# A change to a kernel

A Trainium2 kernel in raw Bass. Each change is traced through the code before it is run; then its result is given, and at the end why.

## The inputs

From the reference program:

~~~python
D_MODEL = 1024
BATCH = 1
SEQ = 128
DEPTH = 1
DEC_BATCH = 1
DEC_SEQ = 512
PAST_LEN = 256
GRID_W = 64
N_HEADS = 8
HEAD_DIM = 64
V_HEAD_DIM = 2 * HEAD_DIM
Q_WIDTH = N_HEADS * 2 * HEAD_DIM
ATTN_WIDTH = N_HEADS * V_HEAD_DIM
ROPE_AXIS_DIM = HEAD_DIM // 2
ROPE_BASE = 10000.0
Q_BLOCK = 128
CHUNK = 128
GMLP_WIDTH = D_MODEL
N_GMLP_GROUPS = 8
GMLP_GROUP_DIM = GMLP_WIDTH // N_GMLP_GROUPS
N_EXPERTS = 16
EC_CAPACITY_FACTOR = 2
D_EXPERT = 2048
IN_WIDTH = 2 * Q_WIDTH + ATTN_WIDTH + 2 * GMLP_WIDTH + 2 * D_MODEL
EPS = 1e-6
kernel_name = "hybrid_diffattn_gmlp_ecmoe_prefix_step"
_drawn_inputs = setup_inputs
def setup_inputs(seed: int = 0) -> dict:
    key = jax.random.key(seed)
    ks = jax.random.split(key, 32)
    f32 = jnp.float32
    nrm = lambda k, shape, s: jax.random.normal(k, shape, f32) * s
    D = D_MODEL
    return {
        'x_prompt': nrm(ks[0], (BATCH, SEQ, D), 1.0),
        'x_sample': nrm(ks[1], (DEC_BATCH, DEC_SEQ, D), 1.0),
        'cache_k': nrm(ks[2], (DEC_BATCH, DEPTH, PAST_LEN, N_HEADS, 2, HEAD_DIM), 1.0),
        'cache_v': nrm(ks[3], (DEC_BATCH, DEPTH, PAST_LEN, N_HEADS, V_HEAD_DIM), 1.0),
        'c': nrm(ks[4], (DEC_BATCH, D), 1.0),
        'c_ctx': nrm(ks[5], (D,), 1.0),
        'w_ada': nrm(ks[6], (DEPTH, D, 6 * D), D ** -0.5),
        'b_ada': nrm(ks[7], (DEPTH, 6 * D), 0.02),
        'norm1_g': 1.0 + nrm(ks[8], (DEPTH, D), 0.02),
        'norm2_g': 1.0 + nrm(ks[9], (DEPTH, D), 0.02),
        'w_in': nrm(ks[10], (DEPTH, D, IN_WIDTH), D ** -0.5),
        'q_norm_g': 1.0 + nrm(ks[11], (DEPTH, HEAD_DIM), 0.02),
        'k_norm_g': 1.0 + nrm(ks[12], (DEPTH, HEAD_DIM), 0.02),
        'lambda_q1': nrm(ks[13], (DEPTH, HEAD_DIM), 0.1),
        'lambda_k1': nrm(ks[14], (DEPTH, HEAD_DIM), 0.1),
        'lambda_q2': nrm(ks[15], (DEPTH, HEAD_DIM), 0.1),
        'lambda_k2': nrm(ks[16], (DEPTH, HEAD_DIM), 0.1),
        'subln_g': 1.0 + nrm(ks[17], (DEPTH, V_HEAD_DIM), 0.02),
        'gmlp_ln_g': 1.0 + nrm(ks[18], (DEPTH, GMLP_WIDTH), 0.02),
        'gmlp_ln_b': nrm(ks[19], (DEPTH, GMLP_WIDTH), 0.02),
        'w_spatial': nrm(ks[20], (DEPTH, N_GMLP_GROUPS, CHUNK, CHUNK), CHUNK ** -0.5),
        'b_spatial': 1.0 + nrm(ks[21], (DEPTH, N_GMLP_GROUPS, CHUNK), 0.02),
        'w_out': nrm(ks[22], (DEPTH, D, D), D ** -0.5),
        'w_router': nrm(ks[23], (DEPTH, D, N_EXPERTS), D ** -0.5),
        'w_gate_e': nrm(ks[24], (DEPTH, N_EXPERTS, D, D_EXPERT), D ** -0.5),
        'w_up_e': nrm(ks[25], (DEPTH, N_EXPERTS, D, D_EXPERT), D ** -0.5),
        'w_down_e': nrm(ks[26], (DEPTH, N_EXPERTS, D_EXPERT, D), D_EXPERT ** -0.5),
    }
def setup_inputs(seed=0):
    import zlib
    import numpy as np
    out = dict(_drawn_inputs(seed))
    spreads = {}
    factors = {'norm1_g': 3.367,
     'norm2_g': 2.952,
     'q_norm_g': 8.0,
     'k_norm_g': 3.112,
     'lambda_q1': 4.781,
     'lambda_k1': 5.044,
     'lambda_q2': 4.768,
     'lambda_k2': 4.994,
     'subln_g': 3.882,
     'gmlp_ln_g': 5.567,
     'gmlp_ln_b': 5.296,
     'b_spatial': 4.607}
    for name, (base, spread) in spreads.items():
        noise = np.random.default_rng([zlib.crc32(name.encode()), seed]).standard_normal(out[name].shape)
        drawn = base * np.exp(spread * noise) if base else spread * noise
        out[name] = __import__('jax').numpy.asarray(drawn.astype(out[name].dtype))
    for name, factor in factors.items():
        out[name] = (out[name] * factor).astype(out[name].dtype)
    return out
~~~

## The kernel

This version passes the check below. Parts that the changes do not touch are left out, as marked.

~~~python
from contextlib import ExitStack
import numpy as np
import concourse.bass as bass
from concourse import mybir
F32 = mybir.dt.float32
F32R = mybir.dt.float32r
U32 = mybir.dt.uint32
ALU = mybir.AluOpType
ACT = mybir.ActivationFunctionType
AX = mybir.AxisListType
P = 128
D = 1024
KT = D // P
LAT = 512
CTX = 128
NL = LAT // P
NT = NL + CTX // P
TOK = LAT + CTX
# ... lines 19 to 21 left out
HD = 64
VD = 128
G = 8
# ... lines 25 to 30 left out
EPS = 1e-6
LAMBDA_INIT = 0.8 - 0.6
CW = 512
CK = 4
NRAW = 3
NRAWX = 3
NRAWE = NRAW + NRAWX
# ... lines 38 to 49 stand in the diff
GATES = [4, 5, 10, 11]
# ... lines 51 to 57 stand in the diff
    before = [m for m in range(n) if RAW_SLOT[m] == RAW_SLOT[n]]
    return before[-1] if before else None
def is_in(kind):
    return kind in COLUMN
def amid(b):
    return b > 4 and b < NB and BLOCKS[b][0] == "ada"
# ... lines 64 to 68 left out
def split_slot(n):
    return SPLIT_SLOT[SPLIT_AT[n]]
def split_before(n):
    before = [m for m in SPLIT[:SPLIT_AT[n]] if split_slot(m) == split_slot(n)]
# ... lines 73 to 75 left out
    for b, (kind, j) in enumerate(BLOCKS[:FIRST_B]):
# ... lines 77 to 81 left out
PIECES = piece_plan()
# ... lines 83 to 90 stand in the diff
STAGE_AT = {s: n for n, s in enumerate(STAGED)}
NSTAGE = 3
# ... lines 93 to 115 left out
TRANSPOSED = [group_qk(0, g) for g in range(GROUPS_QK)]
# ... lines 117 to 145 left out
ORDER = [NL] + list(range(NL))
PLACE = {t: p for p, t in enumerate(ORDER)}
def second_halves():
    first = ORDER[0]
    steps = [("C", 0), ("N", first, 0), ("W", first, 1), ("X", first, 0), ("X", ORDER[1], 0), ("N", first, 1), ("R", first)]
    for p in range(1, NT):
        t, before = ORDER[p], ORDER[p - 1]
# ... lines 153 to 160 left out
    last = ORDER[-1]
# ... lines 162 to 181 left out
    half = HD // 4
# ... lines 183 to 191 left out
    rope = np.stack([a.reshape(NT, P, HD).transpose(1, 0, 2) for a in (cos, sin)], axis=1)
    ident = np.eye(P, dtype=np.float32)
    hilo = np.zeros((P, 2), np.float32)
    for strip in range(4):
        hilo[32 * strip:32 * strip + 2] = np.eye(2, dtype=np.float32)
    pick = np.zeros((P, 12, 2), np.float32)
    for a in range(12):
        pick[a, a] = 1.0
    return {"rope": rope.reshape(P, -1), "ident": ident, "hilo": hilo, "pick": pick.reshape(P, -1)}
def trunk_program(nc, A, O_y, O_ys, O_k, O_v):
    def scratch(name, shape):
        return nc.dram_tensor(name, shape, F32, kind="Internal").ap()
# ... lines 204 to 213 left out
    x_c = A["x_prompt"].rearrange("b p d -> p b d")
# ... lines 215 to 223 left out
    def chunk_source(n):
        kind, j = BLOCKS[n // 2]
        w = {"ada": w_ada, "wo": w_out}.get(kind, w_in)
        c = (COLUMN.get(kind, 0) + j) * CW
        r = (n % 2) * CK * P
        return w[r:r + CK * P, c:c + CW].rearrange("(k p) n -> p k n", p=P)
# ... lines 230 to 234 left out
        half, q = (i - 16) // 4, (i - 16) % 4
# ... lines 236 to 239 left out
    at = [base]
    def place(name, shape, dt=F32, offset=None):
        size = 4 * int(np.prod(shape[1:]))
        o = at[0] if offset is None else offset
        assert o + size <= end, (name, o + size - end)
        if offset is None:
            at[0] += (size + 31) // 32 * 32
        return nc.alloc_sbuf_tensor_at(name, list(shape), dt, offset=o)
# ... lines 248 to 253 stand in the diff
    LOW = at[0]
    ident = place("ident_sb", [P, P])
    cols = place("cols", [P, NROWS])
    mcol = place("mcol", [P, 4, KT, 2])
    amp1 = place("amp1", [P, KT, 2])
    amp2 = place("amp2", [P, KT, 2])
    var = place("var", [P, 40])
    root = place("root", [P, 40])
    rstd = place("rstd", [P, 40])
    newton = place("newton", [P, 40])
    lam = place("lam", [P, 8])
    w_r = place("w_r", [P, KT, E])
    g_sub = place("g_sub", [P, VD])
    KEEP = at[0]
    tab = place("tab", [P, 2, 2, NT, HD])
    gain = place("gain", [P, 2, HD])
    wspT = place("wspT", [P, G, P])
    bstat = place("bstat", [P, NT, 2, 6])
    mv = place("mv", [P, NT, 2])
    hilo = place("hilo_sb", [P, 2])
    pick = place("pick_sb", [P, 12, 2])
    b12 = place("b12", [12, CW])
    cond = place("cond", [P, KT, 32])
    m4 = place("m4", [P, 2, CW])
    grow = place("grow", [2, 2, CW])
    stage = place("stage", [P, NSTAGE, CW])
    WORK = at[0]
# ... lines 281 to 283 left out
    lamv = place("lamv", [P, 4, HD], offset=WORK + 4 * 4 * NT * CW)
    x_in = place("x_in", [P, NT, D], offset=WORK)
    x_junk = place("x_junk", [P, D], offset=WORK + 4 * NT * D)
    rows = place("rows", [NROWS, P], offset=WORK + 4 * NT * D + 4096)
    w_sp = place("w_sp", [P, G, P], offset=WORK + 4 * NT * D + 8192)
# ... lines 289 to 292 left out
    at[0] = base + (NRAW + 2) * SLOT
# ... lines 294 to 297 left out
    at[0] = base + (NRAW + NSPLIT + 2) * SLOT
# ... lines 299 to 302 left out
    at[0] = base + 2 * SLOT
# ... lines 304 to 308 left out
    at[0] = KEEP
# ... lines 310 to 319 left out
    at[0] = WORK - 512
# ... lines 321 to 323 left out
    at[0] = WORK + 4 * NT * D
# ... lines 325 to 338 left out
    at[0] = KEEP + 4 * (3 * NT + 2 * NPAST) * P
# ... lines 340 to 345 left out
    at[0] = KEEP + 4 * (5 * NT + 2 * NPAST) * P + 8 * D
# ... lines 347 to 355 left out
    at[0] = MID
    raw_x = place("raw_x", [P, NRAWX, CK, CW])
# ... lines 358 to 362 left out
    at[0] = KEEP
# ... lines 364 to 373 left out
    gate_c = place("gate_c", [CAP, E])
# ... lines 375 to 381 stand in the diff
        return bank_all[:, i, :]
    with ctx:
        def sem(name):
# ... lines 385 to 397 stand in the diff
        tab_ready, wspT_done, wspT_ready = sems("tab_ready wspT_done wspT_ready")
        sq_free, rstd_ready, swp_ready, qk_ready = sems("sq_free rstd_ready swp_ready qk_ready")
        qk_out = [sem(f"qk_out{i}") for i in range(2)]
        stage_out = [sem(f"stage_out{i}") for i in range(NSTAGE)]
        stage_mul, zn_pre, zn_ready = sems("stage_mul zn_pre zn_ready")
        qk_in, v_in = sem("qk_in"), [sem(f"v_in{i}") for i in range(2)]
        half_done, gate_out, gate_mul = sems("half_done gate_out gate_mul")
# ... lines 405 to 427 left out
        def raw_count(n):
            return 16 * (RAW_SLOT[:n].count(RAW_SLOT[n]) + 1)
        def wait_read(eng, n):
            b = n // 2
            kind, j = BLOCKS[b]
# ... lines 433 to 436 left out
            else:
                eng.wait_ge(piece_done, PIECE_AT[b, NT - 1] + 1)
# ... lines 439 to 442 left out
        def _(sp):
# ... lines 444 to 471 stand in the diff
                c = slice(h * P, h * P + P)
                sp.dma_start(q_h[:, :, :], tiles(q_d)[:, :, c]).then_inc(qk_in, 16)
                sp.dma_start(k_h[:, 0:NPAST], ck[:, :, h, :]).then_inc(qk_in, 16)
                sp.dma_start(k_h[:, NPAST:], tiles(k_d)[:, :, c]).then_inc(qk_in, 16)
            def load_v(h):
                p = h % 2
                if h >= 2:
                    sp.wait_ge(pv_done, NT * (h - 1))
# ... lines 480 to 486 stand in the diff
            sp.wait_ge(sq_free, 4)
# ... lines 488 to 524 left out
            def expert_loads(e, last):
                for i in range(EC):
# ... lines 527 to 529 left out
                    slot = EXPERT_SLOT[j % NRAWE]
                    src = expert_source(e, j) if j < EC else expert_source(e + 1, j - EC)
# ... lines 532 to 540 left out
        def _(act):
            def hi(n):
                act.wait_ge(raw_in[RAW_SLOT[n]], raw_count(n))
# ... lines 544 to 550 stand in the diff
                wait_read(act, SPLIT[i - NSPLIT])
                nc.scalar.activation(w_hi[:, i], raw_slot(slot), ACT.Copy).then_inc(hi_done, 1)
            def ahead(b):
                hi(2 * b + 2)
                hi(2 * b + 3)
# ... lines 556 to 575 stand in the diff
                    n = seen[0]
                    what, which, first, k = TRANSPOSED[n]
                    act.wait_ge(tr_done, n + 1)
                    ps = bank(head_bank(n))
                    if what == "a":
# ... lines 581 to 583 left out
                        nc.scalar.activation(out, ps[:, 0:k * P], ACT.Copy).then_inc(tr_emptied["a"], 1)
                    else:
                        for out, _, src in qk_parts(which, first, ps):
# ... lines 587 to 597 stand in the diff
                    nc.scalar.activation(lam[:, 2:4], lam[:, 0:2], ACT.Exp).then_inc(lam_exps, 1)
# ... lines 599 to 602 left out
                if (kind, j) == ("v", 1):
# ... lines 604 to 624 stand in the diff
                    act.wait_ge(piece_done, n + 1)
                    ps = bank(n % RING)
# ... lines 627 to 774 left out
            def expert(e, first, last):
                for i in range(EC):
# ... lines 777 to 790 left out
                    if not (last and j >= EC):
                        slot = EXPERT_SLOT[j % NRAWE]
# ... lines 793 to 803 left out
        def _(dve):
            chain = [0]
            def link(ins):
                chain[0] += 1
                ins.then_inc(dve_self, 1)
                dve.wait_ge(dve_self, chain[0])
# ... lines 810 to 816 stand in the diff
            def ahead(b):
                lo(2 * b + 2)
                lo(2 * b + 3)
            rooted = [0]
            def ask_root(ins):
                ins.then_inc(var_ready, 1)
            def finish_root(width, signal=None, c=0):
                rooted[0] += 1
                dve.wait_ge(root_done, rooted[0])
                r, t, v = rstd[:, c:c + width], newton[:, c:c + width], var[:, c:c + width]
                link(nc.vector.reciprocal(r, root[:, c:c + width]))
                link(nc.vector.tensor_tensor(t, r, r, ALU.mult))
                link(nc.vector.tensor_tensor(t, t, v, ALU.mult))
                link(nc.vector.tensor_scalar(t, t, -0.5, 1.5, ALU.mult, ALU.add))
                last = nc.vector.tensor_tensor(r, r, t, ALU.mult)
                if signal is None:
                    link(last)
                else:
                    last.then_inc(signal[0], 1)
                    dve.wait_ge(*signal)
# ... lines 837 to 850 stand in the diff
                        dve.wait_ge(grow_out[g % 2], 16)
                    nc.vector.tensor_scalar(grow[:, g % 2, :], bank(7)[0:2, :], 0.5 if g < 2 else 1.0, None, ALU.mult).then_inc(conv_ready, 1)
                else:
# ... lines 854 to 864 stand in the diff
                link(nc.vector.tensor_tensor(o, v, amp.unsqueeze(2).broadcast_to([P, n, P]), ALU.mult))
                return nc.vector.tensor_tensor(o, o, shift.unsqueeze(2).broadcast_to([P, n, P]), ALU.add)
            pending = []
            i_qk = [0]
            def qk_first():
                n = pending[0]
                dve.wait_ge(piece_out_act, emptied_before(PIECE_AT[n, NT - 1] + 1, "act"))
# ... lines 872 to 875 left out
            def qk_rest():
# ... lines 877 to 887 left out
                nc.vector.tensor_tensor(qk_raw[i % 2][:, :, :], qk_raw[i % 2][:, :, :], qk_swp[i % 2][:, :, :], ALU.add).then_inc(qk_ready, 1)
                i_qk[0] += 1
                pending.clear()
            def qk_low(n):
                what, which, first, _ = TRANSPOSED[n]
                dve.wait_ge(qk_hi, of_kind(n + 1, "qk"))
# ... lines 894 to 934 stand in the diff
                        for c in range(2):
                            g = gain[:, i, :].rearrange("p (a s c) -> p a s c", s=2, c=HD // 4)
                            g = g[:, :, ::-1, :] if c else g
                            for t in range(NT):
                                v = tab[:, i, c, t, :].rearrange("p (a s c) -> p a s c", s=2, c=HD // 4)
# ... lines 940 to 945 stand in the diff
                    link(nc.vector.tensor_scalar(lam[:, 5:6], lam[:, 4:5], -1.0, -LAMBDA_INIT, ALU.mult, ALU.add))
                if kind in ("q", "k"):
# ... lines 948 to 977 left out
                if b == SPATIAL_AFTER:
                    for i in range(2 * NT):
                        t, half = i // 2, i % 2
                        n = PIECE_AT["sp", i]
                        dve.wait_ge(piece_done, n + 1)
                        w = ob[:, t, half * CW:(half + 1) * CW].rearrange("p (g c) -> p g c", c=P)
# ... lines 984 to 990 stand in the diff
                dve.wait_ge(exp_done[0], u + 1)
# ... lines 992 to 995 left out
                nc.vector.scalar_tensor_tensor(out=p_0[:, p, 0:nk], in0=p_1[:, p, 0:nk], scalar=rin[:, 1:2], in1=p_0[:, p, 0:nk],
                                               op0=ALU.mult, op1=ALU.add).then_inc(a_done, 1)
# ... lines 998 to 1204 left out
            def expert(e, first, last):
                for i in range(EC):
# ... lines 1207 to 1230 left out
                    if not (last and j >= EC):
                        dve.wait_ge(hi_done, e * EC + (NSP + j + 1))
                        nc.vector.tensor_tensor(w_lo[:, j % NSPLIT], raw_slot(EXPERT_SLOT[j % NRAWE]), w_hi[:, j % NSPLIT],
                                                ALU.subtract).then_inc(lo_done, 1)
# ... lines 1235 to 1238 left out
            expert(E - 1, False, True)
# ... lines 1240 to 1255 stand in the diff
                if p < KT:
                    h, l = h_hi[:, p, 0:LAT], h_lo[:, p, 0:LAT]
                else:
                    k0 = 4 * (p - KT)
                    h, l = h_hi[:, k0:k0 + 4, LAT:TOK], h_lo[:, k0:k0 + 4, LAT:TOK]
                    src = src.rearrange("p (k t) -> p k t", k=4)
                nc.gpsimd.tensor_tensor(l, src, h, ALU.subtract).then_inc(h_ready, 1)
            def swapped_part(i):
# ... lines 1264 to 1268 left out
                nc.gpsimd.tensor_tensor(v, v, rstd[:, 0:8 * NT].unsqueeze(2).broadcast_to([P, 8 * NT, HD]), ALU.mult).then_inc(pool_self, 1)
                pool.wait_ge(pool_self, i + 1)
                s = tab[:, 1 if i < 2 else 0, 1]
                for t in range(NT):
                    x = w[:, t, :].rearrange("p (s d) -> p s d", d=HD)
                    last = nc.gpsimd.tensor_tensor(x, x, s[:, t, :].unsqueeze(1).broadcast_to([P, 8, HD]), ALU.mult)
# ... lines 1275 to 1281 stand in the diff
                i = {"k": 0, "q": 2}[kind] + j
                pool.wait_ge(qk_ready, i + 1)
                c = j * CW
                src = qk_raw[i % 2]
                pool.dma_start(tiles(k_d if kind == "k" else q_d)[:, :, c:c + CW], src[:, :, :]).then_inc(qk_out[i % 2], 16)
# ... lines 1287 to 1289 left out
            for b in range(4, FIRST_B):
                kind, j = BLOCKS[b]
# ... lines 1292 to 1350 left out
        def _(pe):
            def split3(ps, hi, lo, wh, wl, first, last):
                nc.tensor.matmul(ps, hi, wh, start=first, stop=False)
# ... lines 1354 to 1383 stand in the diff
                    ps = piece(p)
                    for i in range(4):
                        t, k = (i, p) if p < KT else (NL, 4 * (p - KT) + i)
                        last = nc.tensor.transpose(ps[:, i * P:(i + 1) * P], x_in[:, t, k * P:(k + 1) * P], ident[:, :])
                    last.then_inc(piece_done, 1)
# ... lines 1389 to 1409 stand in the diff
                for g in range(4):
                    last = nc.tensor.transpose(bank(6)[:, g * P:(g + 1) * P], w_sp[:, 4 * i + g, :], ident[:, :])
                last.then_inc(wspT_done, 1)
            done = [0]
            def transposes(want):
                while done[0] < want:
                    n = done[0]
                    what, which, first, k = TRANSPOSED[n]
# ... lines 1418 to 1425 left out
                    for i in range(k):
                        m = first + i
                        if what == "a":
                            src = p_0[:, which % NP, m * P:(m + 1) * P]
                        else:
                            src = q_h[:, m, :] if m < NT else k_h[:, m - NT, :]
# ... lines 1432 to 1434 left out
            spatial_transposes(0)
# ... lines 1436 to 1463 stand in the diff
                    for i in range(2 * NT):
# ... lines 1465 to 1701 left out
~~~

## The check

Each version is built for the chip and then run in the instruction-level simulator with its race detector on. The run must end, and the outputs must be finite and agree with the reference within bounds. A version can fail by a data race, a semaphore race, a deadlock, NaN or inf, wrong values, a read of memory that it has not written, or a refusal by the build. The simulator fills memory that was never written with NaN and refuses most reads of bytes that still belong to an earlier tile.

## Change 1, to the kernel above

~~~diff
--- before.py
+++ after.py
@@ -38,12 +38,13 @@
 NR = 6
 NP = 3
 NSPLIT = 4
-BLOCKS = ([("ada", a) for a in range(4)]
+BLOCKS = ([("ada", a) for a in (0, 2, 1, 3)]
           + [("k", 0), ("k", 1), ("ada", 4), ("q", 0), ("ada", 5), ("q", 1), ("ada", 6), ("v", 0), ("ada", 7),
              ("zv", 0), ("ada", 8), ("zv", 1), ("ada", 9), ("v", 1), ("ada", 10), ("zu", 0), ("ada", 11), ("zu", 1),
              ("gb", 0), ("gb", 1), ("ga", 0), ("ga", 1), ("wo", 0), ("wo", 1)])
 COLUMN = {"q": 0, "k": 2, "v": 4, "zu": 6, "zv": 8, "ga": 10, "gb": 12}
 NB = len(BLOCKS)
+ADA_AT = {a: i for i, a in enumerate(j for kind, j in BLOCKS if kind == "ada")}
 FIRST_WO = NB - 2
 PRE = 2 * NB
 EC = 24
@@ -51,7 +52,9 @@
 VEC = {0: 0, 1: 0, 2: 1, 3: 1, 6: 2, 7: 2, 8: 3, 9: 3}
 SPATIAL_AFTER = BLOCKS.index(("v", 1))
 FIRST_B = BLOCKS.index(("gb", 0))
-RAW_SLOT = [n % NRAW if n < 2 * FIRST_B else n % 2 for n in range(PRE)]
+FIRST_K = BLOCKS.index(("k", 0))
+OWN_SLOT = {2 * FIRST_K: NRAWE, 2 * FIRST_K + 1: NRAWE + 1}
+RAW_SLOT = [OWN_SLOT[n] if n in OWN_SLOT else n % NRAW if n < 2 * FIRST_K else (n - 2) % NRAW if n < 2 * FIRST_B else n % 2 for n in range(PRE)]
 EXPERT_SLOT = [2, 0, 1] + list(range(NRAW, NRAWE))
 RAW_BEFORE = [RAW_SLOT.count(s) for s in range(NRAWE)]
 def raw_before(n):
@@ -83,8 +86,12 @@
 PIECE_AT = {(a, i): n for n, (a, i, _) in enumerate(PIECES)}
 RING = 6
 NROWS = 40 + 6 * KT
-ADA_BANK = {0: 6, 1: 5, 2: 4, 3: 3}
-H_CHUNK = {2: 0, 4: 1}
+FIRST_ADA = 4
+K_PIECES = [PIECE_AT[FIRST_K, t] for t in range(NL)]
+def ada_bank(a):
+    return 3 if ADA_AT[a] < FIRST_ADA else 6
+def piece_bank(n):
+    return (2, 6)[n % 2] if n < 2 * NT else n % RING
 def emptied_before(n, who):
     return sum(1 for p in PIECES[:n] if p[2] == who)
 STAGED = [(b, t) for b, (kind, _) in enumerate(BLOCKS) if kind in ("v", "zu") for t in range(NT)]
@@ -248,6 +255,7 @@
     raw = place("raw", [P, NRAW, CK, CW])
     w_hi = place("w_hi", [P, NSPLIT, CK, CW], F32R)
     w_lo = place("w_lo", [P, NSPLIT, CK, CW], F32R)
+    raw_k = place("raw_k", [P, 2, CK, CW], offset=at[0] - 2 * 4 * CK * CW)
     MID = at[0]
     h_hi = place("h_hi", [P, KT, TOK], F32R)
     h_lo = place("h_lo", [P, KT, TOK], F32R)
@@ -375,7 +383,7 @@
     assert at[0] <= WORK
     xg = place("xg", [CAP, D], offset=WORK)
     def raw_slot(i):
-        return raw[:, i] if i < NRAW else raw_x[:, i - NRAW]
+        return raw[:, i] if i < NRAW else raw_x[:, i - NRAW] if i < NRAWE else raw_k[:, i - NRAWE]
     ctx = ExitStack()
     bank_all = nc.alloc_psum_tensor("banks", [P, 8, CW], F32)
     def bank(i):
@@ -385,13 +393,13 @@
             return ctx.enter_context(nc.semaphore(name))
         def sems(names):
             return [sem(n) for n in names.split()]
-        raw_in = [sem(f"raw_in{i}") for i in range(NRAWE)]
+        raw_in = [sem(f"raw_in{i}") for i in range(NRAWE + len(OWN_SLOT))]
         hi_done, lo_done, chunk_read = sems("hi_done lo_done chunk_read")
         dve_self, pool_self = sems("dve_self pool_self")
-        rows_in, const_in, x_load, lam_in, wsp_in, ln_in, wr_in = sems("rows_in const_in x_load lam_in wsp_in ln_in wr_in")
+        rows_in, const_in, x_load, xc_load, lam_in, wsp_in, ln_in, wr_in = sems("rows_in const_in x_load xc_load lam_in wsp_in ln_in wr_in")
         rowsT_done, cols_ready, cond_ready, lam_sums, lam_exps = sems("rowsT_done cols_ready cond_ready lam_sums lam_exps")
         var_ready, log_ready, root_done = sems("var_ready log_ready root_done")
-        ssum_ready, xn_ready, h_hi_ready, h_ready = sems("ssum_ready xn_ready h_hi_ready h_ready")
+        ssum_ready, xn_ready, amp_ready, h_hi_ready, h_ready, k_hi, k_lo = sems("ssum_ready xn_ready amp_ready h_hi_ready h_ready k_hi k_lo")
         ada_done, m4_ready, conv_done, conv_ready = sems("ada_done m4_ready conv_done conv_ready")
         grow_out = [sem(f"grow_out{i}") for i in range(2)]
         piece_done, piece_out_act, piece_out_dve = sems("piece_done piece_out_act piece_out_dve")
@@ -444,28 +452,27 @@
             def load(n):
                 m = raw_before(n)
                 if m is not None and BLOCKS[m // 2][0] == "ada":
-                    sp.wait_ge(ada_done, 2 * BLOCKS[m // 2][1] + m % 2 + 1)
+                    sp.wait_ge(ada_done, 2 * ADA_AT[BLOCKS[m // 2][1]] + m % 2 + 1)
                 elif m is not None:
                     sp.wait_ge(lo_done, SPLIT_AT[m] + 1)
-                sp.dma_start(raw[:, RAW_SLOT[n]], chunk_source(n)).then_inc(raw_in[RAW_SLOT[n]], 16)
+                sp.dma_start(raw_slot(RAW_SLOT[n]), chunk_source(n)).then_inc(raw_in[RAW_SLOT[n]], 16)
             def load_expert(i):
                 slot = EXPERT_SLOT[i]
                 sp.dma_start(raw_slot(slot), expert_source(0, i)).then_inc(raw_in[slot], 16)
-            for i, name in enumerate(["c", "c_ctx", "norm1_g", "norm2_g"]):
-                v = A[name]
-                flat = v.rearrange("(k p) -> k p", p=P) if len(v.shape) == 1 else v.rearrange("z (k p) -> (z k) p", p=P)
-                sp.dma_start(rows[8 * i:8 * i + 8, :], flat).then_inc(rows_in, 16)
-            sp.dma_start(rows[32:40, :], A["b_spatial"].rearrange("z g p -> (z g) p")).then_inc(rows_in, 16)
-            sp.dma_start(rows[40:NROWS, :], A["b_ada"].rearrange("z (k p) -> (z k) p", p=P)).then_inc(rows_in, 16)
-            sp.dma_start(ident[:, :], A["ident"]).then_inc(rows_in, 16)
-            load(0)
-            load(1)
             sp.dma_start(x_in[:, 0:NL, :], x_l).then_inc(x_load, 16)
-            load(2)
-            sp.dma_start(x_in[:, NL:NT, :], x_c).then_inc(x_load, 16)
-            sp.dma_start(hilo[:, :], A["hilo"]).then_inc(const_in, 16)
-            sp.dma_start(pick[:, :, :].rearrange("p a b -> p (a b)"), A["pick"]).then_inc(const_in, 16)
-            sp.dma_start(b12[:, :], A["b_ada"].rearrange("z (a n) -> (z a) n", n=CW)).then_inc(const_in, 16)
+            for n in range(NRAW):
+                load(n)
+            sp.dma_start(x_in[:, NL:NT, :], x_c).then_inc(xc_load, 16)
+            for n in (3, 2 * FIRST_K, 4, 5, 2 * FIRST_K + 1, 6, 7):
+                load(n)
+            for i, name in enumerate(["lambda_q1", "lambda_k1", "lambda_q2", "lambda_k2"]):
+                sp.dma_start(lamv[:, i, :], A[name].broadcast_to([P, HD])).then_inc(lam_in, 16)
+            sp.dma_start(g_sub[:, :], A["subln_g"].broadcast_to([P, VD])).then_inc(lam_in, 16)
+            for i, name in enumerate(["q_norm_g", "k_norm_g"]):
+                sp.dma_start(tab[:, i, :, :, :].rearrange("p a t d -> p (a t d)"), A["rope"]).then_inc(lam_in, 16)
+                sp.dma_start(gain[:, i, :], A[name].broadcast_to([P, HD])).then_inc(lam_in, 16)
+            sp.dma_start(w_sp[:, :, :], A["w_spatial"].rearrange("z g p q -> p (z g) q")).then_inc(wsp_in, 16)
+            sp.dma_start(w_r[:, :, :], A["w_router"].rearrange("z (k p) e -> p (z k) e", p=P)).then_inc(wr_in, 16)
             def load_qk(h):
                 if h >= 1:
                     sp.wait_ge(tr_done, transposed_upto("qk", h - 1))
@@ -480,7 +487,7 @@
                 c = slice(h * P, h * P + P)
                 sp.dma_start(v_h[p][:, 0:NPAST], cv[:, :, h, :]).then_inc(v_in[p], 16)
                 sp.dma_start(v_h[p][:, NPAST:], tiles(v_d)[:, :, c]).then_inc(v_in[p], 16)
-            for n in range(NRAW, 2 * FIRST_B + 2):
+            for n in range(2 * FIRST_K + 2, 2 * FIRST_B + 2):
                 load(n)
             sp.wait_ge(qk_out[0], 48)
             sp.wait_ge(qk_out[1], 48)
@@ -544,7 +551,7 @@
                 before = split_before(n)
                 if before is not None:
                     wait_read(act, before)
-                nc.scalar.activation(w_hi[:, split_slot(n)], raw[:, RAW_SLOT[n]], ACT.Copy).then_inc(hi_done, 1)
+                nc.scalar.activation(w_hi[:, split_slot(n)], raw_slot(RAW_SLOT[n]), ACT.Copy).then_inc(hi_done, 1)
             def hi_expert(i):
                 slot = EXPERT_SLOT[i]
                 act.wait_ge(raw_in[slot], 16 * (RAW_BEFORE[slot] + 1))
@@ -556,20 +563,59 @@
             def take_root(n, width, c=0):
                 act.wait_ge(var_ready, n + 1)
                 nc.scalar.activation(root[:, c:c + width], var[:, c:c + width], ACT.Sqrt).then_inc(root_done, 1)
+            for i, name in enumerate(["c", "c_ctx", "norm1_g", "norm2_g"]):
+                v = A[name]
+                flat = v.rearrange("(k p) -> k p", p=P) if len(v.shape) == 1 else v.rearrange("z (k p) -> (z k) p", p=P)
+                act.dma_start(rows[8 * i:8 * i + 8, :], flat).then_inc(rows_in, 16)
+            act.dma_start(rows[32:40, :], A["b_spatial"].rearrange("z g p -> (z g) p")).then_inc(rows_in, 16)
+            act.dma_start(rows[40:NROWS, :], A["b_ada"].rearrange("z (k p) -> (z k) p", p=P)).then_inc(rows_in, 16)
+            act.dma_start(ident[:, :], A["ident"]).then_inc(rows_in, 16)
+            act.dma_start(hilo[:, :], A["hilo"]).then_inc(const_in, 16)
+            act.dma_start(pick[:, :, :].rearrange("p a b -> p (a b)"), A["pick"]).then_inc(const_in, 16)
+            act.dma_start(b12[:, :], A["b_ada"].rearrange("z (a n) -> (z a) n", n=CW)).then_inc(const_in, 16)
             act.wait_ge(cols_ready, 1)
             nc.scalar.activation(cond[:, :, 0:2], cols[:, 0:16].rearrange("p (a k) -> p k a", k=KT), ACT.Silu).then_inc(cond_ready, 1)
-            def take_ada(j):
-                act.wait_ge(ada_done, 2 * j + 2)
-                if j >= 2:
-                    act.wait_ge(conv_done, j - 1)
-                nc.scalar.activation(m4[:, j % 2, :], bank(ADA_BANK.get(j, 6)), ACT.Copy).then_inc(m4_ready, 1)
-            take_ada(0)
-            act.wait_ge(x_load, 32)
-            for t in range(NT):
+            def take_ada(a):
+                i = ADA_AT[a]
+                act.wait_ge(ada_done, 2 * i + 2)
+                if i >= 2:
+                    act.wait_ge(conv_done, i - 1)
+                nc.scalar.activation(m4[:, i % 2, :], bank(ada_bank(a)), ACT.Copy).then_inc(m4_ready, 1)
+            def square(t):
                 if t >= 1:
                     act.wait_ge(ssum_ready, t)
                 nc.scalar.activation(x_junk[:, :], x_in[:, t, :], ACT.Square, accum_out=newton[:, t:t + 1]).then_inc(ssum_ready, 1)
-            take_root(0, NT)
+            def hidden_hi(p):
+                act.wait_ge(piece_out_dve, p + 1)
+                src = stage[:, p % NSTAGE, :]
+                if p < KT:
+                    out = h_hi[:, p, 0:LAT]
+                else:
+                    k0 = 4 * (p - KT)
+                    out = h_hi[:, k0:k0 + 4, LAT:TOK]
+                    src = src.rearrange("p (k t) -> p k t", k=4)
+                nc.scalar.activation(out, src, ACT.Copy).then_inc(h_hi_ready, 1)
+            act.wait_ge(x_load, 16)
+            for t in range(NL):
+                square(t)
+            take_root(0, NL)
+            take_ada(0)
+            act.wait_ge(xc_load, 16)
+            square(NL)
+            take_root(1, 1, NL)
+            take_ada(2)
+            n = 2 * FIRST_K
+            act.wait_ge(raw_in[RAW_SLOT[n]], raw_count(n))
+            for k in range(CK):
+                nc.scalar.activation(w_hi[:, split_slot(n), k], raw_slot(RAW_SLOT[n])[:, k], ACT.Copy).then_inc(*((k_hi, 1) if k < CK - 1 else (hi_done, 1)))
+            for p in range(3):
+                hidden_hi(p)
+            hi(n + 1)
+            hidden_hi(3)
+            take_ada(1)
+            take_ada(3)
+            for p in range(4, 2 * NT):
+                hidden_hi(p)
             seen = [0]
             def copy_out(want):
                 while seen[0] < want:
@@ -587,11 +633,11 @@
                             last = nc.scalar.activation(out, src, ACT.Copy)
                         last.then_inc(qk_hi, 1)
                     seen[0] += 1
-            roots = [1]
+            roots = [2]
             qk_pending = []
-            for b in range(FIRST_B):
+            for b in range(FIRST_K, FIRST_B):
                 kind, j = BLOCKS[b]
-                if b >= 4 and kind != "ada" and not amid(b + 1):
+                if kind != "ada" and not amid(b + 1):
                     ahead(b)
                 if b == 4:
                     act.wait_ge(lam_sums, 1)
@@ -604,21 +650,7 @@
                     take_root(roots[0], NT)
                     roots[0] += 1
                 if kind == "ada":
-                    if j >= 1:
-                        take_ada(j)
-                    if j == 3:
-                        for p in range(2 * NT):
-                            act.wait_ge(piece_out_dve, p + 1)
-                            src = stage[:, p % NSTAGE, :]
-                            if p < KT:
-                                out = h_hi[:, p, 0:LAT]
-                            else:
-                                k0 = 4 * (p - KT)
-                                out = h_hi[:, k0:k0 + 4, LAT:TOK]
-                                src = src.rearrange("p (k t) -> p k t", k=4)
-                            nc.scalar.activation(out, src, ACT.Copy).then_inc(h_hi_ready, 1)
-                            if p in H_CHUNK:
-                                hi(2 * b + 2 + H_CHUNK[p])
+                    take_ada(j)
                     continue
                 for t in range(NT):
                     n = PIECE_AT[b, t]
@@ -810,7 +842,7 @@
             def lo(n):
                 dve.wait_ge(hi_done, SPLIT_AT[n] + 1)
                 slot = split_slot(n)
-                nc.vector.tensor_tensor(w_lo[:, slot], raw[:, RAW_SLOT[n]], w_hi[:, slot], ALU.subtract).then_inc(lo_done, 1)
+                nc.vector.tensor_tensor(w_lo[:, slot], raw_slot(RAW_SLOT[n]), w_hi[:, slot], ALU.subtract).then_inc(lo_done, 1)
             def lo_expert(i):
                 dve.wait_ge(hi_done, NSP + i + 1)
                 nc.vector.tensor_tensor(w_lo[:, i], raw_slot(EXPERT_SLOT[i]), w_hi[:, i], ALU.subtract).then_inc(lo_done, 1)
@@ -837,14 +869,9 @@
             link(nc.vector.memset(cond[:, :, :], 0.0))
             dve.wait_ge(rowsT_done, 1)
             nc.vector.tensor_copy(cols[:, :], bank(7)[:, 0:NROWS]).then_inc(cols_ready, 1)
-            dve.wait_ge(ssum_ready, NT)
-            ask_root(nc.vector.tensor_scalar(var[:, 0:NT], newton[:, 0:NT], 1.0 / D, EPS, ALU.mult, ALU.add))
-            dve.wait_ge(var_ready, 1)
-            finish_root(NT)
-            for t in range(NT):
-                nc.vector.tensor_scalar(x_in[:, t, :], x_in[:, t, :], rstd[:, t:t + 1], None, ALU.mult).then_inc(xn_ready, 1)
             def conv(a):
-                dve.wait_ge(conv_done, a + 1)
+                i = ADA_AT[a]
+                dve.wait_ge(conv_done, i + 1)
                 if a in GATES:
                     g = GATES.index(a)
                     if g >= 2:
@@ -854,11 +881,11 @@
                     bias = cols[:, 40 + 4 * a:44 + 4 * a].unsqueeze(2).broadcast_to([P, 4, 2])
                     nc.vector.tensor_tensor(mcol[:, VEC[a], 4 * (a % 2):4 * (a % 2) + 4, :], bank(7)[:, 0:8].rearrange("p (k c) -> p k c", c=2),
                                             bias, ALU.add).then_inc(conv_ready, 1)
-                dve.wait_ge(conv_ready, a + 1)
-            def amplitude(out, vec, first):
-                g = cols[:, first:first + KT].unsqueeze(2).broadcast_to([P, KT, 2])
-                link(nc.vector.scalar_tensor_tensor(out=out[:, :, :], in0=mcol[:, vec, :, :], scalar=1.0, in1=g,
-                                                    op0=ALU.add, op1=ALU.mult))
+                dve.wait_ge(conv_ready, i + 1)
+            def amplitude(out, vec, first, k0, k1):
+                g = cols[:, first + k0:first + k1].unsqueeze(2).broadcast_to([P, k1 - k0, 2])
+                return nc.vector.scalar_tensor_tensor(out=out[:, k0:k1, :], in0=mcol[:, vec, k0:k1, :], scalar=1.0, in1=g,
+                                                      op0=ALU.add, op1=ALU.mult)
             def modulated(out, ps, k, n, amp, shift):
                 v = ps.rearrange("p (k t) -> p k t", k=n)
                 o = out.rearrange("p (k t) -> p k t", k=n)
@@ -894,41 +921,64 @@
                 for hi, out, src in qk_parts(which, first, bank(head_bank(n))):
                     last = nc.vector.tensor_tensor(out, src, hi, ALU.subtract)
                 last.then_inc(tr_emptied["qk"], 1)
-            for b in range(FIRST_B):
+            def normed(tiles):
+                t0, t1 = tiles[0], tiles[-1] + 1
+                dve.wait_ge(ssum_ready, t1)
+                nc.vector.tensor_scalar(var[:, t0:t1], newton[:, t0:t1], 1.0 / D, EPS, ALU.mult, ALU.add).then_inc(var_ready, 1)
+                dve.wait_ge(var_ready, rooted[0] + 1)
+                finish_root(t1 - t0, None, t0)
+                for t in tiles:
+                    nc.vector.tensor_scalar(x_in[:, t, :], x_in[:, t, :], rstd[:, t:t + 1], None, ALU.mult).then_inc(xn_ready, 1)
+            def hidden(p):
+                dve.wait_ge(piece_done, p + 1)
+                if p >= NSTAGE:
+                    dve.wait_ge(h_ready, p - NSTAGE + 1)
+                if p < KT:
+                    last = nc.vector.tensor_scalar(stage[:, p % NSTAGE, :], bank(piece_bank(p)), amp1[:, p, 0:1], mcol[:, 0, p, 0:1], ALU.mult, ALU.add)
+                else:
+                    k0 = 4 * (p - KT)
+                    last = modulated(stage[:, p % NSTAGE, :], bank(piece_bank(p)), k0, 4, amp1[:, k0:k0 + 4, 1], mcol[:, 0, k0:k0 + 4, 1])
+                last.then_inc(piece_out_dve, 1)
+            def first_lo(k):
+                n = 2 * FIRST_K
+                dve.wait_ge(*((k_hi, k + 1) if k < CK - 1 else (hi_done, 1)))
+                nc.vector.tensor_tensor(w_lo[:, split_slot(n), k], raw_slot(RAW_SLOT[n])[:, k], w_hi[:, split_slot(n), k],
+                                        ALU.subtract).then_inc(*((k_lo, 1) if k < CK - 1 else (lo_done, 1)))
+            normed(range(NL))
+            conv(0)
+            normed([NL])
+            conv(2)
+            amplitude(amp1, 1, 16, 0, CK).then_inc(amp_ready, 1)
+            dve.wait_ge(amp_ready, 1)
+            first_lo(0)
+            hidden(0)
+            first_lo(1)
+            hidden(1)
+            first_lo(2)
+            first_lo(3)
+            hidden(2)
+            lo(2 * FIRST_K + 1)
+            hidden(3)
+            conv(1)
+            conv(3)
+            amplitude(amp1, 1, 16, CK, KT).then_inc(amp_ready, 1)
+            dve.wait_ge(amp_ready, 2)
+            for p in range(4, 2 * NT):
+                hidden(p)
+            dve.wait_ge(lam_in, 16 * 9)
+            for i in range(2):
+                link(nc.vector.tensor_tensor(lamv[:, 2 * i, :], lamv[:, 2 * i, :], lamv[:, 2 * i + 1, :], ALU.mult))
+            nc.vector.tensor_reduce(lam[:, 0:2], lamv[:, :, :].rearrange("p (a b) d -> p a b d", b=2)[:, :, 0, :], axis=AX.X,
+                                    op=ALU.add).then_inc(lam_sums, 1)
+            for b in range(FIRST_K, FIRST_B):
                 kind, j = BLOCKS[b]
                 if pending:
                     qk_first()
-                if b >= 4 and kind != "ada" and not amid(b + 1):
+                if kind != "ada" and not amid(b + 1):
                     ahead(b)
                 if pending:
                     qk_rest()
-                if kind == "ada" and b < 4:
-                    if j >= 1:
-                        conv(j - 1)
-                    if j == 3:
-                        conv(3)
-                        amplitude(amp1, 1, 16)
-                        for p in range(2 * NT):
-                            dve.wait_ge(piece_done, p + 1)
-                            if p >= NSTAGE:
-                                dve.wait_ge(h_ready, p - NSTAGE + 1)
-                            if p < KT:
-                                last = nc.vector.tensor_scalar(stage[:, p % NSTAGE, :], bank(p % RING), amp1[:, p, 0:1], mcol[:, 0, p, 0:1],
-                                                               ALU.mult, ALU.add)
-                            else:
-                                k0 = 4 * (p - KT)
-                                last = modulated(stage[:, p % NSTAGE, :], bank(p % RING), k0, 4, amp1[:, k0:k0 + 4, 1], mcol[:, 0, k0:k0 + 4, 1])
-                            last.then_inc(piece_out_dve, 1)
-                            if p in H_CHUNK:
-                                lo(2 * b + 2 + H_CHUNK[p])
-                        dve.wait_ge(lam_in, 16 * 9)
-                        for i in range(2):
-                            link(nc.vector.tensor_tensor(lamv[:, 2 * i, :], lamv[:, 2 * i, :], lamv[:, 2 * i + 1, :], ALU.mult))
-                        nc.vector.tensor_reduce(lam[:, 0:2], lamv[:, :, :].rearrange("p (a b) d -> p a b d", b=2)[:, :, 0, :], axis=AX.X,
-                                                op=ALU.add).then_inc(lam_sums, 1)
-                        for i in range(2):
-                            dve.wait_ge(wspT_done, i + 1)
-                            nc.vector.tensor_copy(wspT[:, 4 * i:4 * i + 4, :].rearrange("p g q -> p (g q)"), bank(6)[:, :]).then_inc(wspT_ready, 1)
+                if kind == "ada":
                     continue
                 if b == 4:
                     for i in range(2):
@@ -940,6 +990,9 @@
                                 nc.vector.tensor_tensor(v, v, g, ALU.mult)
                     nc.vector.tensor_scalar(g_sub[:, :], g_sub[:, :], 1.0 - LAMBDA_INIT, None, ALU.mult).then_inc(tab_ready, 1)
                     dve.wait_ge(tab_ready, 1)
+                    for i in range(2):
+                        dve.wait_ge(wspT_done, i + 1)
+                        nc.vector.tensor_copy(wspT[:, 4 * i:4 * i + 4, :].rearrange("p g q -> p (g q)"), bank(6)[:, :]).then_inc(wspT_ready, 1)
                 if b == 5:
                     dve.wait_ge(lam_exps, 1)
                     link(nc.vector.tensor_tensor(lam[:, 4:5], lam[:, 2:3], lam[:, 3:4], ALU.subtract))
@@ -984,7 +1037,7 @@
                         bias = cols[:, 32 + 4 * half:36 + 4 * half].unsqueeze(2).broadcast_to([P, 4, P])
                         nc.vector.tensor_tensor(w, bank(n % RING).rearrange("p (g c) -> p g c", c=P), bias, ALU.add).then_inc(piece_out_dve, 1)
                     dve.wait_ge(piece_out_dve, emptied_before(PIECE_AT["sp", 2 * NT - 1] + 1, "dve"))
-            amplitude(amp2, 3, 24)
+            link(amplitude(amp2, 3, 24, 0, KT))
             def combine(u):
                 p, nk = u % NP, unit_keys(u)[1] * P
                 rin = rinv[:, u % NR, :]
@@ -1240,16 +1293,6 @@
             gated_output(E - 1, 1, False)
         @block.gpsimd
         def _(pool):
-            pool.wait_ge(ada_done, 3)
-            for i, name in enumerate(["lambda_q1", "lambda_k1", "lambda_q2", "lambda_k2"]):
-                pool.dma_start(lamv[:, i, :], A[name].broadcast_to([P, HD])).then_inc(lam_in, 16)
-            pool.dma_start(g_sub[:, :], A["subln_g"].broadcast_to([P, VD])).then_inc(lam_in, 16)
-            pool.dma_start(w_sp[:, :, :], A["w_spatial"].rearrange("z g p q -> p (z g) q")).then_inc(wsp_in, 16)
-            pool.wait_ge(ada_done, 6)
-            for i, name in enumerate(["q_norm_g", "k_norm_g"]):
-                pool.dma_start(tab[:, i, :, :, :].rearrange("p a t d -> p (a t d)"), A["rope"]).then_inc(lam_in, 16)
-                pool.dma_start(gain[:, i, :], A[name].broadcast_to([P, HD])).then_inc(lam_in, 16)
-            pool.dma_start(w_r[:, :, :], A["w_router"].rearrange("z (k p) e -> p (z k) e", p=P)).then_inc(wr_in, 16)
             for p in range(2 * NT):
                 pool.wait_ge(h_hi_ready, p + 1)
                 src = stage[:, p % NSTAGE, :]
@@ -1275,7 +1318,7 @@
                 last.then_inc(swp_ready, 1)
             def gate_store(g):
                 a = GATES[g]
-                pool.wait_ge(conv_ready, a + 1)
+                pool.wait_ge(conv_ready, ADA_AT[a] + 1)
                 pool.dma_start(gate_d[:, g // 2, (g % 2) * CW:(g % 2 + 1) * CW], grow[:, g % 2, :]).then_inc(grow_out[g % 2], 16)
             def qk_store(which):
                 kind, j = which
@@ -1354,30 +1397,40 @@
                 nc.tensor.matmul(ps, lo, wh, start=False, stop=False)
                 return nc.tensor.matmul(ps, hi, wl, start=False, stop=last)
             def piece(n):
-                if n >= RING:
+                if n < 2 * NT:
+                    if n >= 2:
+                        pe.wait_ge(piece_out_dve, n - 1)
+                elif n == K_PIECES[-1] + 1:
+                    pe.wait_ge(piece_out_dve, 2 * NT - 1)
+                elif n > K_PIECES[-1] + 2:
                     who = PIECES[n - RING][2]
                     pe.wait_ge(piece_out_act if who == "act" else piece_out_dve, emptied_before(n - RING + 1, who))
-                return bank(n % RING)
-            def ada(a, b):
-                if a >= len(ADA_BANK):
-                    pe.wait_ge(m4_ready, a)
-                out = bank(ADA_BANK.get(a, 6))
-                for n in (2 * b, 2 * b + 1):
-                    pe.wait_ge(raw_in[RAW_SLOT[n]], raw_count(n))
-                    for k in range(CK):
-                        last = nc.tensor.matmul(out[32 * k:32 * k + 32, :], cond[:, (n % 2) * CK + k, :], raw[:, RAW_SLOT[n], k, :],
-                                                start=(n % 2 == 0), stop=(n % 2 == 1))
-                    last.then_inc(ada_done, 1)
+                return bank(piece_bank(n))
+            def ada_half(a, half):
+                i = ADA_AT[a]
+                if half == 0 and i >= 1 and i != FIRST_ADA:
+                    pe.wait_ge(m4_ready, i)
+                out = bank(ada_bank(a))
+                n = 2 * BLOCKS.index(("ada", a)) + half
+                pe.wait_ge(raw_in[RAW_SLOT[n]], raw_count(n))
+                for k in range(CK):
+                    last = nc.tensor.matmul(out[32 * k:32 * k + 32, :], cond[:, half * CK + k, :], raw[:, RAW_SLOT[n], k, :],
+                                            start=(half == 0), stop=(half == 1))
+                last.then_inc(ada_done, 1)
+            def ada(a):
+                for half in range(2):
+                    ada_half(a, half)
             def conv(a):
-                pe.wait_ge(m4_ready, a + 1)
-                if a >= 1:
-                    pe.wait_ge(conv_ready, a)
+                i = ADA_AT[a]
+                pe.wait_ge(m4_ready, i + 1)
+                if i >= 1:
+                    pe.wait_ge(conv_ready, i)
                 if a in GATES:
-                    nc.tensor.matmul(bank(7)[0:2, :], hilo[:, :], m4[:, a % 2, :], start=True, stop=False)
+                    nc.tensor.matmul(bank(7)[0:2, :], hilo[:, :], m4[:, i % 2, :], start=True, stop=False)
                     last = nc.tensor.matmul(bank(7)[0:2, :], pick[0:12, a, :], b12[:, :], start=False, stop=True)
                 else:
                     for k in range(4):
-                        last = nc.tensor.matmul(bank(7)[:, 2 * k:2 * k + 2], m4[:, a % 2, k * P:(k + 1) * P], hilo[:, :], start=True, stop=True)
+                        last = nc.tensor.matmul(bank(7)[:, 2 * k:2 * k + 2], m4[:, i % 2, k * P:(k + 1) * P], hilo[:, :], start=True, stop=True)
                 last.then_inc(conv_done, 1)
             def token_pieces(lo_, hi_):
                 for p in range(lo_, hi_):
@@ -1389,21 +1442,47 @@
             pe.wait_ge(rows_in, 112)
             nc.tensor.transpose(bank(7)[:, 0:NROWS], rows[:, :], ident[0:NROWS, 0:NROWS]).then_inc(rowsT_done, 1)
             pe.wait_ge(cond_ready, 1)
-            ada(0, 0)
-            ada(1, 1)
+            ada(0)
             pe.wait_ge(const_in, 48)
             conv(0)
-            ada(2, 2)
+            pe.wait_ge(xn_ready, NL)
+            token_pieces(0, 1)
+            ada(2)
+            token_pieces(1, 2)
+            conv(2)
+            def first_products(kk, tiles):
+                n = 2 * FIRST_K + kk // CK
+                if tiles[0] == 0:
+                    pe.wait_ge(*((k_lo, kk + 1) if kk < CK - 1 else (lo_done, kk // CK + 1)))
+                    pe.wait_ge(h_ready, kk + 1)
+                for t in tiles:
+                    last = split3(bank(piece_bank(K_PIECES[t])), h_hi[:, kk, t * P:(t + 1) * P], h_lo[:, kk, t * P:(t + 1) * P],
+                                  w_hi[:, split_slot(n), kk % CK, :], w_lo[:, split_slot(n), kk % CK, :], kk == 0, kk == KT - 1)
+                    if kk == KT - 1:
+                        last.then_inc(piece_done, 1)
+            first_products(0, range(NL))
+            token_pieces(2, 3)
+            first_products(1, range(NL))
+            token_pieces(3, 4)
+            ada(1)
+            first_products(2, range(NL))
+            ada(3)
+            conv(1)
+            first_products(3, range(2))
+            conv(3)
+            first_products(3, range(2, NL))
+            token_pieces(4, 6)
+            first_products(4, range(NL))
+            token_pieces(6, 7)
+            first_products(5, range(NL))
+            token_pieces(7, 8)
+            first_products(6, range(NL))
             pe.wait_ge(xn_ready, NT)
-            token_pieces(0, 3)
-            conv(1)
-            ada(3, 3)
-            conv(2)
-            conv(3)
-            token_pieces(3, 2 * NT)
+            token_pieces(8, 2 * NT)
+            first_products(7, range(NL))
             def spatial_transposes(i):
                 if i == 0:
-                    pe.wait_ge(m4_ready, 4)
+                    pe.wait_ge(piece_out_dve, 2 * NT)
                     pe.wait_ge(wsp_in, 16)
                 else:
                     pe.wait_ge(wspT_ready, 1)
@@ -1436,28 +1515,26 @@
             for b in range(4, FIRST_B):
                 kind, j = BLOCKS[b]
                 if not amid(b):
-                    for t in range(NT):
+                    for t in range(NL if b == FIRST_K else 0, NT):
                         ps = piece(PIECE_AT[b, t])
                         for n in (2 * b, 2 * b + 1):
                             if t == 0:
                                 pe.wait_ge(lo_done, SPLIT_AT[n] + 1)
                             for k in range(CK):
                                 kk = (n % 2) * CK + k
-                                if b == 4 and t == 0:
-                                    pe.wait_ge(h_ready, kk + 1)
-                                if b == 4 and t == NL and kk == 0:
+                                if b == FIRST_K and t == NL and kk == 0:
                                     pe.wait_ge(h_ready, 2 * NT)
                                 last = split3(ps, h_hi[:, kk, t * P:(t + 1) * P], h_lo[:, kk, t * P:(t + 1) * P],
                                               w_hi[:, split_slot(n), k, :], w_lo[:, split_slot(n), k, :], kk == 0, kk == KT - 1)
                         last.then_inc(piece_done, 1)
-                        if b == 4 and t == 0:
+                        if b == FIRST_K and t == NL:
                             spatial_transposes(1)
-                        if b == 4 and t == 1:
+                        if b == FIRST_K + 1 and t == 0:
                             pe.wait_ge(wspT_ready, 2)
                         if t == 0 and BLOCKS[b - 1][0] == "ada" and b > 4:
                             conv(BLOCKS[b - 1][1])
                         if t == AMID_TILE and amid(b + 1):
-                            ada(BLOCKS[b + 1][1], b + 1)
+                            ada(BLOCKS[b + 1][1])
                         if b == FIRST_B - 1 and 1 <= t <= GROUPS_QK:
                             transposes(t)
                 if b == SPATIAL_AFTER:
~~~

### Trace

1. Hunks in diff order.
- BLOCKS: the first four ada blocks become 0, 2, 1, 3; `ADA_AT` maps each to its position.
- `OWN_SLOT` gives chunks 8 and 9 raw slots 6 and 7; RAW_SLOT is renumbered after them.
- `ada_bank`, `piece_bank`: PSUM banks 3, 6 and 2.
- `raw_k` is laid over the last two slots of `w_lo`; `raw_slot` reaches it.
- Semaphores: two more raw_in, xc_load, amp_ready, k_hi, k_lo.
- SP: new load order, constants moved here. Act: row and constant DMAs, a new prologue, `roots = [2]`.
- DVE: `normed`, `hidden`, `first_lo`, split amplitude, wspT copies moved to b == 4.
- Pool: constant loads and their waits removed; gate_store index.
- PE: `piece`, `ada_half`, `conv`, `first_products`, spatial transposes moved.

2. Slots. k0 is block 4, and FIRST_B is 22. RAW_SLOT for n=0..7 is 0,1,2,0,1,2,0,1; n=8,9 give 6,7; n=10,11,12,13 give 2,0,1,2; n=41,42,43 give 0,1,2; n=44,45 give 0,1. `load(3)` waits ada_done 1, load(4) 2, load(5) 3 (BLOCKS[1] is ada 2, position 1), load(6) 4, load(7) 5, load(10) 6, load(11) 7, load(12) 8. Each equals the half that last read the slot. `raw_count(10)` is 48 and slot 2 was loaded at n=2, 5, 10. The loop restarts at n=10, so no chunk is skipped or repeated.

3. Does `raw_k` collide with `w_lo`? It covers w_lo slots 2 and 3. Assuming the unprinted SPLIT_SLOT starts 0,1,2,3, chunks 8 and 9 write slots 0 and 1, and lo(10) is the first write over raw_k[0]. lo(10) comes after `hidden(9)`, which waits piece_done 10. PE issues token piece 9 after waiting lo_done 2, so both splits have finished reading. Act's reads precede hi_done 2. Closed on that assumption. No space is added, since the placement carries an offset.

4. Constants. Rows: 4+1+1+1 = 7 DMAs, and PE waits 112. const_in has three, 48. lam_in: 4+1+4 = 9, and DVE waits 144. lamv lies at WORK+40960; x_in ends at 20480, x_junk at 24576, rows at 28672, w_sp at 32768. Dropping Pool's ada_done waits therefore exposes none of these printed buffers. The DMAs are plain copies, legal from SP and Act.

5. Roots. Act squares tiles 0..3; DVE waits ssum_ready 4, raises var_ready to 1, and Act's `take_root(0, NL)` gives root_done 1. square(4) waits xc_load and ssum 4, writing newton column 4 while DVE rewrites columns 0..3: disjoint. `normed([NL])` waits ssum 5, raises var_ready to 2, waits `rooted[0] + 1` = 2, then root_done 2. Later roots start at 2 on both sides. Each same-engine read after write carries a wait, as the Trainium skill's VectorE page requires.

6. First PE trips. ada(0) writes bank 3; conv(0) waits m4_ready 1. token piece 0 (xn_ready 4) goes to bank 2; ada(2), position 1, waits m4_ready 1 before reusing bank 3. Piece 1 goes to bank 6. conv(2) waits m4_ready 2 and conv_ready 1. `VEC` puts ada 0 in vector 0 and ada 2 in vector 1, first halves, exactly what `amplitude(amp1, 1, 16, 0, CK)` and hidden(0..3) need.

7. Can the middle interlock? first_products(0) needs k_lo 1 and h_ready 1: DVE does first_lo(0), hidden(0); Act splits chunk 8, then hidden_hi(0). Piece 2 waits piece_out_dve 1. first_products(1) needs k_lo 2, h_ready 2. Piece 3 waits 2. hidden(2) needs piece_done 3, satisfied. Act's hi(9) follows hidden_hi(2), which needs hidden(2), and that stands before DVE's lo(9). hidden(3) then gives hidden_hi(3), take_ada(1) and m4_ready 3, which PE's ada(3) awaits after ada(1) and first_products(2). conv(1) waits m4_ready 3, conv_ready 2; take_ada(3) needs conv_done 2; conv(3) waits m4_ready 4, conv_ready 3. No cycle.

8. Second half. Pieces 4 and 5 wait piece_out_dve 3 and 4; hidden(4) follows the second amplitude. first_products(4) needs lo_done 2, h_ready 5. Pieces 6 and 7 wait 5 and 6; first_products(6) needs h_ready 7. Pieces 8, 9 wait 7, 8, then first_products(7) needs h_ready 8 and raises piece_done to 11..14, after the ten token pieces. The count remains in piece order.

9. PSUM groups. K pieces 10..13 stay open in banks 4, 5, 0, 1, while the other writes use 2, 3, 6, 7. The Trainium skill's PSUM page limits a first_mm clear to one bank and its written quadrants, so partial sums survive. Piece 14 takes bank 2 after piece_out_dve 9, which covers piece 8. Piece 15 takes bank 3 unguarded in `piece`, but PE's conv(3) already waited m4_ready 4, take_ada(3)'s read. Piece 16 resumes the ring wait on piece 10. Closed.

10. Bank 6: piece 9 is its last token use; `spatial_transposes(0)` waits piece_out_dve 10. Transposes(1) waits wspT_ready 1. DVE copies at b == 4 after ahead(4) and tab; PE's piece 14 needs nothing later from DVE, so no deadlock. ada(4) skips its m4_ready wait, but wspT_ready 2 is waited at b=5, t=0, ahead of the ada call at any AMID_TILE.

11. WORK reuse: does an evacuation overwrite x_in or w_sp early? Act writes k0 only after piece_done 11, past every token transpose in PE order. If 10240-byte qk buffers are stacked from WORK, w_sp groups 0..3 fall in the third buffer's tile 4 and groups 4..7 in the fourth's tile 0. Transposes(0) precedes piece 14; transposes(1) follows it and precedes k1's first piece. The new placement fits that, though the buffer lines are left out.

12. Stage: hidden(p) for p ≥ 3 waits h_ready p-2, so Pool has finished p-3 and Act before it. gate_store, conv and take_ada agree for a ≥ 4, where ADA_AT[a] is a. amp2 remains linked.

13. The tail of the ring. Formerly chunk 43 sat in slot 1, and load(45) waited for its lo. Now 43 sits in slot 2, load(44) waits ada_done for 41 and load(45) waits lo of 42, so SP no longer waits for lo(43) there. A tensor is placed from `base + 2 * SLOT`, which is raw slot 2, in left-out lines. If SP fills it straight after load(45), for instance with head 0's values, that write would race with the split of chunk 43. `sp.wait_ge(sq_free, 4)` suggests q_h lies over the square scratch instead. load_qk(1) waits tr_done, which follows lo(43). What lies in slot 2 and what guards its first writer, or the first expert load there, is not printed.

14. Weighing. Every printed wait closes with correct counts, banks and order, and no cycle appears. The riskiest new access is lo(10) over raw_k, closed by `hidden(9)`'s wait on piece_done 10. The remaining risk is a race on raw slot 2 after chunk 43, possible only through unseen lines. The forecast is a pass, with a data race as the alternative.

Verdict before the run: it passes the check (chance of passing: 71 in 100).

### Result

The version passed the check.

## Why change 1 passed

A near version failed with a data race:

~~~text
PsumBankConflict: PSUM bank conflict (core 0): DVE READ(banks) and the earlier Activation READ(banks) both use PSUM bank 2, partitions 0-31, and nothing orders them: the earlier instruction is Activation instruction #25 and engine DVE is only synchronized with Activation instructions through #21.
Prior Instruction I-685 : ACT Activation wait:S[piece_done]>=1 out=[dt.float32r@h_hi_53_set:[[5120, 128], [1, 512]]] in=[dt.float32@banks_set+1024:[[4096, 128], [1, 512]], dt.float32@mcol_57_set:[[64, 128], [1, 1]], dt.float32@amp1_58_set:[[16, 128], [1, 1]], 0] func=ActivationFunctionType.Identity  update:S[h_hi_ready]++1
[cut]
~~~

From that version to this one:

~~~diff
--- before.py
+++ after.py
@@ -587,15 +587,13 @@
                 nc.scalar.activation(x_junk[:, :], x_in[:, t, :], ACT.Square, accum_out=newton[:, t:t + 1]).then_inc(ssum_ready, 1)
             def hidden_hi(p):
+                act.wait_ge(piece_out_dve, p + 1)
+                src = stage[:, p % NSTAGE, :]
                 if p < KT:
-                    if p % CK == 0:
-                        act.wait_ge(amp_ready, p // CK + 1)
-                    act.wait_ge(piece_done, p + 1)
-                    nc.scalar.activation(h_hi[:, p, 0:LAT], bank(piece_bank(p)), ACT.Identity, scale=amp1[:, p, 0:1],
-                                         bias=mcol[:, 0, p, 0:1]).then_inc(h_hi_ready, 1)
+                    out = h_hi[:, p, 0:LAT]
                 else:
                     k0 = 4 * (p - KT)
-                    act.wait_ge(piece_out_dve, p + 1)
-                    nc.scalar.activation(h_hi[:, k0:k0 + 4, LAT:TOK], stage[:, p % NSTAGE, :].rearrange("p (k t) -> p k t", k=4),
-                                         ACT.Copy).then_inc(h_hi_ready, 1)
+                    out = h_hi[:, k0:k0 + 4, LAT:TOK]
+                    src = src.rearrange("p (k t) -> p k t", k=4)
+                nc.scalar.activation(out, src, ACT.Copy).then_inc(h_hi_ready, 1)
             act.wait_ge(x_load, 16)
             for t in range(NL):
@@ -1298,5 +1296,4 @@
             for p in range(2 * NT):
                 pool.wait_ge(h_hi_ready, p + 1)
-                pool.wait_ge(piece_out_dve, p + 1)
                 src = stage[:, p % NSTAGE, :]
                 if p < KT:
@@ -1404,5 +1401,4 @@
                     if n >= 2:
                         pe.wait_ge(piece_out_dve, n - 1)
-                        pe.wait_ge(h_hi_ready, n - 1)
                 elif n == K_PIECES[-1] + 1:
                     pe.wait_ge(piece_out_dve, 2 * NT - 1)
~~~

The easiest break is two engines reading one PSUM bank during the hidden pieces. In the near version `hidden_hi` read `bank(piece_bank(p))` on Act after waiting only `piece_done` (and `amp_ready`), while DVE's `hidden(p)` read the same bank after `piece_done`. The message shows Act reading `banks_set+1024` with `piece_done>=1`: 1024 fp32 is bank 2, where `piece_bank` puts piece 0. The DVE read is not printed by id; it is likely `hidden(0)`.

In the passing version DVE alone reads the token pieces from PSUM. Act waits `act.wait_ge(piece_out_dve, p + 1)` and takes `stage[:, p % NSTAGE, :]` in SBUF. So PE may reuse a bank on `pe.wait_ge(piece_out_dve, n - 1)` alone; the near version's extra `h_hi_ready` wait guarded Act's bank read, which no longer exists.

The rule comes from the message and from the Trainium skill's PSUM page: two engines on one bank and quadrant collide, reads against reads included. The kernel before the change had the same single reader and the same stage copy.

On a chip. No chip run of this version is shown, and a pass in the simulator leaves that open.

The trace in hindsight. The forecast was right. Steps 9 and 12 came nearest: banks and stage reuse were followed, but no step stated that DVE is the only reader of a token bank, and step 14 ranked `raw_k` as riskiest.

Step 4 is false in one number: "rows at 28672". Read as end offsets, like the rest of that list, rows ends at 25088 (24576 + 512); 28672 is where w_sp starts. The disjointness still holds.

Step 3 assumed the start of SPLIT_SLOT; steps 11 and 13 rested on left-out buffer lines. The pass settles, for the simulator, step 13's doubt about raw slot 2.

To carry over. When a change moves PSUM pieces to new banks and splits their evacuation between Act and DVE, list every reader of each bank and check that a wait orders each pair, reads against reads included.
